# A change to a kernel

A Trainium2 kernel in Tile. Each change is traced through the code before it is run; then its result is given, and at the end why.

## The inputs

From the reference program:

~~~python
D_MODEL = 1024
BATCH = 1
SEQ = 256
DEPTH = 2
HEAD_DIM = 64
N_HEADS_A = D_MODEL // (2 * HEAD_DIM)
N_HEADS_B = D_MODEL // (2 * HEAD_DIM)
N_KV_B = N_HEADS_B // 4
N_HEADS_C = D_MODEL // HEAD_DIM
WINDOW_B = 128
DILATION_PAIRS = ((128, 1), (512, 4), (2048, 16))
BLOCK = 128
D_FF = 4 * D_MODEL
EPS = 1e-6
EVEN_IN_WIDTH = 3 * N_HEADS_A * HEAD_DIM + N_HEADS_B * HEAD_DIM + 2 * N_KV_B * HEAD_DIM
EVEN_MIX_WIDTH = (N_HEADS_A + N_HEADS_B) * HEAD_DIM
ODD_IN_WIDTH = 3 * N_HEADS_C * HEAD_DIM + N_HEADS_C
ODD_MIX_WIDTH = N_HEADS_C * HEAD_DIM
N_MIXERS = 2
N_ML_LAYERS = (DEPTH + 1) // 2
N_NSA_LAYERS = DEPTH // 2
RMS_EPS = 1e-6
LN_EPS = 1e-6
NEG_INF = -1e30
ML_INNER = 2 * D_MODEL
ML_HEADS = 4
ML_DH = ML_INNER // ML_HEADS
ML_CONV = 4
ML_QKV_BLK = 4
ML_NBLK = ML_INNER // ML_QKV_BLK
ML_CHUNK = 64
NSA_HEADS = 16
NSA_GROUPS = 4
NSA_HPG = NSA_HEADS // NSA_GROUPS
NSA_DK = 64
NSA_DV = 64
NSA_INNER = NSA_HEADS * NSA_DV
ROPE_DIM = NSA_DK // 4
CMP_BLOCK = 32
def setup_inputs(seed=0):
    out = dict(first_inputs(seed))
    for name, value in second_inputs(seed + 1).items():
        if name != "x":
            out[name + "_2"] = value
    return out
def setup_inputs(seed=0):
    import zlib
    import numpy as np
    out = dict(_drawn_inputs(seed))
    spreads = {}
    factors = {'g_mix': 3.781,
     'a_q_gain': 8.0,
     'a_k_gain': 8.0,
     'b_q_gain': 8.0,
     'b_k_gain': 8.0,
     'c_q_gain': 8.0,
     'c_k_gain': 8.0,
     'ml_norm_2': 3.593,
     'ml_conv_b_2': 3.734,
     'ml_ln_w_2': 8.0,
     'ml_skip_2': 8.0,
     'nsa_norm_2': 8.0,
     'nsa_b_gate_2': 29.739,
     'nsa_cmp_pe_2': 8.0,
     'final_norm_2': 25.84,
     'b_sinks': 38.913}
    for name, (base, spread) in spreads.items():
        noise = np.random.default_rng([zlib.crc32(name.encode()), seed]).standard_normal(out[name].shape)
        drawn = base * np.exp(spread * noise) if base else spread * noise
        out[name] = __import__('jax').numpy.asarray(drawn.astype(out[name].dtype))
    for name, factor in factors.items():
        out[name] = (out[name] * factor).astype(out[name].dtype)
    return out
~~~

## The kernel

This version passes the check below. Parts that the changes do not touch are left out, as marked.

~~~python
from contextlib import ExitStack
import numpy as np
import concourse.bass as bass
import concourse.tile as tile
from concourse import mybir
F32 = mybir.dt.float32
F32R = mybir.dt.float32r
I32 = mybir.dt.int32
AF = mybir.ActivationFunctionType
ALU = mybir.AluOpType
AX = mybir.AxisListType
PE = mybir.EngineType.PE
P = 128
T = 256
KT = 8
EPS = 1e-6
# ... lines 17 to 23 stand in the diff
PSUM = dict(s=2, t=2, o=1)
class Cols:
    def __init__(self, **widths):
        self.at, n = {}, 0
        for k, w in widths.items():
            self.at[k] = (n, w)
            n += w
        self.n = n
    def __call__(self, t, k):
        o, w = self.at[k]
        return t[:, o:o + w]
    def fill(self, arrays):
        out = np.zeros((P, self.n), np.float32)
        for k, a in arrays.items():
            o, w = self.at[k]
            a = np.asarray(a, np.float32).reshape(a.shape[0], -1)
            assert a.shape[1] == w, (k, a.shape, w)
            out[:a.shape[0], o:o + w] = a
        return out
VEC = Cols(g=48, hg=6, sink=8, bf=1, cw=64, cb=16, lnw=16, skip=16, bif=8, bg=48, pe=32)
CST = Cols(ident=128, causal=256, mlmask=256, gmask=32, gsum=8, cc=32, ss=32, cmp=30, any=2, rmask=8,
           sel=16)
MLW = Cols(wq=64, wk=64, wv=64, wqr=256, wif=1536)
class Builder:
    def __init__(self, tc, aps):
        self.tc, self.nc, self.d = tc, tc.nc, aps
# ... lines 50 to 55 stand in the diff
        with self.tc.tile_pool(name="warm", bufs=1) as pool:
            z = pool.tile([P, 512], F32, name="zero", tag="zero")
            nc.vector.memset(z, 0.0)
            ps = self.pa.tile([P, 512], F32, name="t", tag="t", bufs=PSUM["t"])
            for i in range(WARM):
                nc.tensor.matmul(ps, z[:, :P], z, start=i == 0, stop=i == WARM - 1)
        for c in range(2):
            w, hi, lo = self.chunk_tiles()
# ... lines 64 to 71 left out
            self.ready.append((hi, lo))
# ... lines 73 to 77 left out
    def cut(self, w, hi, lo, s):
        self.nc.scalar.activation(hi[:, s], w[:, s], AF.Copy)
        self.nc.vector.tensor_tensor(lo[:, s], w[:, s], hi[:, s].bitcast(F32), op=ALU.subtract)
    def prepare(self):
# ... lines 82 to 86 left out
        if self.chunk_no in RAW:
            self.ready.append(w)
        else:
            for s in (slice(0, 1024), slice(1024, 2048)):
                self.cut(w, hi, lo, s)
            self.ready.append((hi, lo))
        self.chunk_no += 1
    def chunk(self):
        while len(self.ready) <= AHEAD and self.chunk_no < self.chunks:
            self.prepare()
        return self.ready.pop(0)
    def split(self, hi, lo, src):
        self.nc.scalar.activation(hi, src, AF.Copy)
        self.nc.vector.tensor_tensor(lo, src, hi.bitcast(F32), op=ALU.subtract)
    def gemm_tok(self, n=512, spare=False):
        nc = self.nc
        if spare:
            ps = [self.pa.tile([P, 512], F32, name="s", tag="s", bufs=PSUM["s"]) for _ in range(2)]
        else:
            ps = [self.pg.tile([P, 512], F32, name="g", tag="g") for _ in range(2)]
        per = 2048 // n
        for c in range(KT // per):
            hi, lo = self.chunk()
            for k in range(per):
                kt = c * per + k
                sl = slice(k * n, k * n + n)
                for b in range(2):
                    xh = self.xh[:, kt, b * P:(b + 1) * P]
                    xl = self.xl[:, kt, b * P:(b + 1) * P]
                    nc.tensor.matmul(ps[b][:, :n], xh, hi[:, sl], start=kt == 0, stop=False)
                    nc.tensor.matmul(ps[b][:, :n], xh, lo[:, sl], start=False, stop=False)
                    nc.tensor.matmul(ps[b][:, :n], xl, hi[:, sl], start=False, stop=kt == KT - 1)
        return [p[:, :n] for p in ps]
    def gemm_small(self, hi, lo, n):
        nc = self.nc
        o = self.pg.tile([P, 512], F32, name="g", tag="g")[:n, :T]
        for kt in range(KT):
            nc.tensor.matmul(o, hi[:, kt], self.xh[:, kt], start=kt == 0, stop=False)
            nc.tensor.matmul(o, hi[:, kt], self.xl[:, kt], start=False, stop=False)
            nc.tensor.matmul(o, lo[:, kt], self.xh[:, kt], start=False, stop=kt == KT - 1)
        return o
    def bank(self):
        return {"ps": self.pg.tile([P, 2, T], F32, name="g", tag="g"), "new": True}
    def bank_add(self, bank, w, blk, acts, last):
        nc = self.nc
        hi, lo = w
        for i, (ah, al) in enumerate(acts):
            for j in range(2):
                s = slice((blk + 2 * i + j) * P, (blk + 2 * i + j + 1) * P)
                o = bank["ps"][:, j]
                nc.tensor.matmul(o, hi[:, s], ah, start=bank["new"], stop=False)
# ... lines 138 to 151 stand in the diff
        t = self.small.tile([P, n], F32, name="rs_t", tag=f"rs_t{n}", bufs=2)
        nc.vector.tensor_scalar(t.bitcast(I32), v.bitcast(I32), 1, None, op0=ALU.logical_shift_right)
        nc.vector.tensor_scalar(y.bitcast(I32), t.bitcast(I32), -1.0, float(0x5F3759DF),
                                op0=ALU.mult, op1=ALU.add)
        for c in (3.0, 12.0, 768.0):
            if n > 2:
                nc.vector.tensor_tensor(t, y, y, op=ALU.mult)
                nc.vector.tensor_tensor(t, t, v, op=ALU.mult)
# ... lines 160 to 163 left out
            nc.vector.scalar_tensor_tensor(y, t, c, y, op0=ALU.subtract, op1=ALU.mult)
        nc.vector.tensor_scalar(y, y, -1.0 / 8192.0, None, op0=ALU.mult)
    def norm_tile(self, kt, gi):
        nc = self.nc
        x = self.xT[:, kt]
        g = VEC(self.vec, "g")[:, gi * KT + kt:gi * KT + kt + 1]
        nc.scalar.activation(self.xh[:, kt], x, AF.Copy, scale=g)
        nc.vector.scalar_tensor_tensor(self.xl[:, kt], x, g, self.xh[:, kt].bitcast(F32),
                                       op0=ALU.mult, op1=ALU.subtract)
    def norm_square(self, kt):
# ... lines 174 to 178 left out
        else:
            sq = self.small.tile([P, T], F32, name="sq", tag="sq", bufs=2)
            nc.scalar.activation(sq, x, AF.Square)
            nc.vector.tensor_tensor(self.acc, self.acc, sq, op=ALU.add)
    def norm_end(self, kind, tag="t"):
        nc = self.nc
        ps = self.pa.tile([P, 512], F32, name=tag, tag=tag, bufs=PSUM[tag])
# ... lines 186 to 189 left out
        nc.vector.tensor_scalar(v, ps[:, :2], 1.0 / 1024.0, EPS, op0=ALU.mult, op1=ALU.add)
# ... lines 191 to 195 left out
    def rstd_row(self, scale=1.0):
        nc = self.nc
        ps = self.pa.tile([P, 512], F32, name="t", tag="t", bufs=PSUM["t"])
        for b in range(2):
            nc.tensor.matmul(ps[:, b * P:(b + 1) * P], self.rstd[:, b:b + 1].to_broadcast([P, P]),
                             self.ident, start=True, stop=True)
        row = self.small.tile([P, T], F32, name="row", tag="row", bufs=2)
        nc.scalar.activation(row, ps[:, :T], AF.Copy, scale=scale)
        return row
    def residual(self, n0, ps, gi, row=None, last=True):
        nc = self.nc
        x = self.xT[:, n0:n0 + 2]
        if row is not None:
            t = self.small.tile([P, 2, T], F32, name="res", tag="res", bufs=1)
            nc.vector.tensor_tensor(t, ps, row.unsqueeze(1).to_broadcast([P, 2, T]), op=ALU.mult)
            ps = t
        nc.vector.tensor_tensor(x, ps, x, op=ALU.add)
        if not last:
            return
        for kt in (n0, n0 + 1):
            if gi is not None:
# ... lines 217 to 231 stand in the diff
            hh = pool.tile([P, 32, T], F32R, name="hh", tag="hh", bufs=1)
            hl = pool.tile([P, 32, T], F32R, name="hl", tag="hl", bufs=1)
            for n in range(16):
                ps = self.gemm_feat()
                r = pool.tile([P, 2, T], F32, name="relu", tag="relu")
                s = pool.tile([P, 2, T], F32, name="rsq", tag="rsq")
                nc.scalar.activation(r, ps, AF.Relu)
                nc.vector.tensor_tensor(s, r, r, op=ALU.mult)
                self.split(hh[:, 2 * n:2 * n + 2], hl[:, 2 * n:2 * n + 2], s)
# ... lines 241 to 244 left out
            for n in range(4):
                b = self.bank()
                for c in range(4):
                    acts = [(hh[:, 8 * c + k], hl[:, 8 * c + k]) for k in range(8)]
                    self.bank_add(b, self.chunk(), 0, acts, c == 3)
                self.residual(2 * n, b["ps"], gi_next, row)
    def tok_evac(self, pool, ps, tag, sq=None, width=512, bufs=1):
        nc = self.nc
        t = pool.tile([P, 2, width], F32, name=tag, tag=tag, bufs=bufs)
        for b in range(2):
            nc.scalar.activation(t[:, b], ps[b], AF.Copy, scale=self.rstd[:, b:b + 1])
            if sq is not None:
                ss, nh = sq
                s = pool.tile([P, width], F32, name="hsq", tag="hsq", bufs=2)
                nc.scalar.activation(s[:, :nh * 64], ps[b][:, :nh * 64], AF.Square, scale=self.rstd[:, b:b + 1])
                nc.vector.tensor_reduce(ss[:, b], s[:, :nh * 64].rearrange("p (h d) -> p h d", d=64),
                                        axis=AX.X, op=ALU.add)
        return t
    def head_norm(self, pool, ss, tiles):
# ... lines 264 to 267 left out
        nc.vector.tensor_scalar(v, ss.rearrange("p b h -> p (b h)"), 1.0 / 64.0, EPS, op0=ALU.mult, op1=ALU.add)
        self.rsqrt(r.rearrange("p b h -> p (b h)"), v)
        h0 = 0
        for t, nh in tiles:
            for b in range(2):
                x = t[:, b, :nh * 64].rearrange("p (h d) -> p h d", d=64)
                nc.vector.tensor_tensor(x, x, r[:, b, h0:h0 + nh].unsqueeze(2).to_broadcast([P, nh, 64]),
                                        op=ALU.mult)
            h0 += nh
    def transposed(self, t, c0, n):
        nc = self.nc
        ps = self.pa.tile([P, 2, T], F32, name="t", tag="t", bufs=PSUM["t"])
        for i in range(n):
            for b in range(2):
                nc.tensor.transpose(ps[:, i, b * P:(b + 1) * P], t[:, b, c0 + i * P:c0 + (i + 1) * P], self.ident)
        return ps[:, :n]
    def to_feat(self, dst, t, c0, scale=None):
        ps = self.transposed(t, c0, dst.shape[1])
        self.nc.scalar.activation(dst, ps, AF.Copy, scale=1.0 if scale is None else scale)
    def stack_queries(self, dst, t, c0):
        nc = self.nc
        ps = self.transposed(t, c0, dst.shape[1])
        for e in range(2):
            own, other = slice(64 * e, 64 * e + 64), slice(64 - 64 * e, 128 - 64 * e)
            nc.scalar.activation(dst[own, :, e], ps[own], AF.Copy)
            nc.vector.tensor_tensor(dst[other, :, e], ps[own], dst[own, :, e].bitcast(F32), op=ALU.subtract)
    def stack_keys(self, dst, t, c0, scale):
        nc = self.nc
        ps = self.transposed(t, c0, dst.shape[1])
        for e in range(2):
            own = slice(64 * e, 64 * e + 64)
            sc = scale if isinstance(scale, float) else scale[own]
            for o in (e, 1 - e):
                nc.scalar.activation(dst[64 * o:64 * o + 64, :, e, o], ps[own], AF.Copy, scale=sc)
            for o in range(2):
                nc.vector.scalar_tensor_tensor(dst[64 - 64 * o:128 - 64 * o, :, e, o], ps[own], sc,
                                               dst[own, :, e, e].bitcast(F32), op0=ALU.mult, op1=ALU.subtract)
    def softmax(self, pool, srcs, table, gate=None, nsink=None, sink=None):
        nc = self.nc
        n = len(srcs)
        Ls = [pool.tile([P, 384], F32, name="L", tag="L", bufs=4) for _ in srcs]
# ... lines 309 to 312 left out
        for i, b, c, tb in blocks:
            nc.vector.tensor_tensor_reduce(Ls[i][:, c], srcs[i][b], table[:, tb], op0=ALU.add, op1=ALU.min, scale=-1.0,
                                           scalar=BIG if nsink is None else nsink, accum_out=nm[:, b, i:i + 1])
        for i, b, c, tb in blocks:
            nc.scalar.activation(Ls[i][:, c], Ls[i][:, c], AF.Exp, bias=nm[:, b, i:i + 1], scale=-1.0,
                                 accum_out=den[:, b, i:i + 1])
        if sink is not None:
            es = pool.tile([P, 2, 1], F32, name="es", tag="es", bufs=4)
            nc.scalar.activation(es, nm, AF.Exp, bias=sink, scale=1.0)
            nc.vector.tensor_tensor(den, den, es, op=ALU.add)
        inv = pool.tile([P, 2, n], F32, name="inv", tag="inv", bufs=4)
        nc.vector.reciprocal(inv, den)
        if gate is not None:
            nc.vector.tensor_tensor(inv, inv, gate, op=ALU.mult)
        for i, b, c, tb in blocks:
            if gate is not None and b:
                nc.scalar.activation(Ls[i][:, c], Ls[i][:, c], AF.Copy, scale=inv[:, b, i:i + 1])
# ... lines 330 to 332 left out
    def weights_T(self, pool, L):
        nc = self.nc
        ps = self.pa.tile([P, 512], F32, name="t", tag="t", bufs=PSUM["t"])
        for i in range(3):
            nc.tensor.transpose(ps[:, i * P:(i + 1) * P], L[:, i * P:(i + 1) * P], self.ident)
# ... lines 338 to 340 left out
    def scores(self, q, ks, extra=None):
        nc = self.nc
        s = self.pa.tile([P, 512], F32, name="s", tag="s", bufs=PSUM["s"])
        for c, t0, w in ((0, 0, P), (P, P, 2 * P)):
            for i, k in enumerate(ks):
                nc.tensor.matmul(s[:, c:c + w], q[:, t0:t0 + P], k[:, :w], start=c == 0 and i == 0,
                                 stop=extra is None and c > 0 and i == len(ks) - 1)
        if extra is not None:
# ... lines 349 to 354 left out
    def causal_heads(self, pool, qk, v, vcol, tables, yh, yl, npair, extra=None, sinks=None):
        def weights(h):
# ... lines 357 to 360 left out
            if sinks is not None:
# ... lines 362 to 364 left out
        for p in range(npair):
            o = self.pa.tile([P, 512], F32, name="o", tag="o", bufs=PSUM["o"])
            for e in range(2):
                h = 2 * p + e
                if h + LEAD < 2 * npair:
                    ahead.append(weights(h + LEAD))
                pt = self.weights_T(pool, ahead.pop(0))
                self.pv(o, 64 * e, pt, v, vcol(p, e), True, True)
            self.split(yh[:, p], yl[:, p], o[:, :T])
    def layer0(self):
        nc, tc = self.nc, self.tc
        hg = VEC(self.vec, "hg")
        with tc.tile_pool(name="l0", bufs=2) as pool:
# ... lines 378 to 383 left out
            sink = VEC(self.vec, "sink")
# ... lines 385 to 387 left out
            yh = pool.tile([P, 8, T], F32R, name="yh", tag="yh", bufs=1)
            yl = pool.tile([P, 8, T], F32R, name="yl", tag="yl", bufs=1)
# ... lines 390 to 419 left out
            self.out_proj([(yh[:, i], yl[:, i]) for i in range(4, 8)], True, 1)
    def layer1(self):
        nc, tc = self.nc, self.tc
        hg = VEC(self.vec, "hg")
        with tc.tile_pool(name="l1", bufs=2) as pool:
            wf = pool.tile([P, KT, 16], F32, name="wf", tag="wf", bufs=1)
            nc.gpsimd.dma_start(out=wf, in_=self.d["wf"])
            wfh = pool.tile([P, KT, 16], F32R, name="wfh", tag="wfh", bufs=1)
            wfl = pool.tile([P, KT, 16], F32R, name="wfl", tag="wfl", bufs=1)
            self.split(wfh, wfl, wf)
            gk = pool.tile([P, 1], F32, name="gk1", tag="gk1", bufs=1)
            nc.vector.scalar_tensor_tensor(gk, hg[:, 4:5], 0.125, hg[:, 5:6], op0=ALU.mult, op1=ALU.mult)
            yh = pool.tile([P, 8, T], F32R, name="yh", tag="yh", bufs=1)
            yl = pool.tile([P, 8, T], F32R, name="yl", tag="yl", bufs=1)
            negc = pool.tile([48, 384], F32R, name="negc", tag="negc", bufs=1)
            nc.vector.memset(negc.bitcast(F32), 0.0)
            causal = CST(self.cst, "causal")
            def forget():
# ... lines 438 to 440 left out
                a = pool.tile([16, T], F32, name="fa", tag="fa", bufs=1)
                nc.vector.tensor_tensor(f, o, row[:16], op=ALU.mult)
                nc.vector.tensor_scalar(f, f, VEC(self.vec, "bf")[:16], None, op0=ALU.add)
                self.log_sigmoid(f, a)
                one = pool.tile([16, T], F32, name="fone", tag="fone", bufs=1)
                nc.vector.memset(one, 1.0)
                c = pool.tile([16, T], F32, name="fc", tag="fc", bufs=1)
                nc.vector.tensor_tensor_scan(c, one, f, 0.0, op0=ALU.mult, op1=ALU.add)
                for a, w in ((0, P), (P, T)):
                    nc.scalar.activation(negc[:16, a:a + w], c[:, :w], AF.Copy, scale=-1.0)
                    nc.vector.scalar_tensor_tensor(negc[32:48, a:a + w], c[:, :w], -1.0, negc[:16, a:a + w].bitcast(F32),
                                                   op0=ALU.mult, op1=ALU.subtract)
            def extra(h0):
                return lambda h: (self.selr[:, h0 + h:h0 + h + 1].to_broadcast([48, P]), negc)
            for g in range(2):
# ... lines 456 to 466 left out
                for p in (0, 2):
                    qst.append(pool.tile([P, 2, 2, T], F32R, name="qst", tag=f"qst{p}", bufs=1))
                    self.stack_queries(qst[-1], q, p * P)
                    kst.append(pool.tile([P, 2, 2, 2, T], F32R, name="kst", tag=f"kst{p}", bufs=1))
                    self.stack_keys(kst[-1], k, p * P, gk)
                self.causal_heads(pool, lambda p, e: (qst[p // 2][:, p % 2, e],
                                                      [kst[p // 2][:, p % 2, e, o] for o in range(2)]), v,
                                  lambda p, e: (2 * p + e) * 64, lambda h: causal,
                                  yh[:, 4 * g:], yl[:, 4 * g:], 4, extra=extra(8 * g))
            self.out_proj([(yh[:, i], yl[:, i]) for i in range(4)], False)
            self.out_proj([(yh[:, i], yl[:, i]) for i in range(4, 8)], True, 3)
    def log_sigmoid(self, f, a):
        nc = self.nc
        nc.vector.scalar_tensor_tensor(a, f, -1.0, f, op0=ALU.mult, op1=ALU.min)
        nc.scalar.activation(a, a, AF.Exp)
        nc.scalar.activation(a, a, AF.Ln, bias=1.0)
        nc.vector.scalar_tensor_tensor(f, f, 0.0, a, op0=ALU.min, op1=ALU.subtract)
    def mlstm_fold(self):
        nc, tc = self.nc, self.tc
        with tc.tile_pool(name="mlw", bufs=1) as tmp:
# ... lines 487 to 491 left out
            for s, nm in enumerate(("wq", "wk", "wv")):
                w = MLW(mlw, nm).rearrange("p (x i) -> p (x i)", i=4)
                tv = t.rearrange("p (xi c) -> p xi c", c=8)
                nc.vector.tensor_tensor(tv, w.unsqueeze(2).to_broadcast([P, 64, 8]),
                                        wif[:, s].rearrange("p x i c -> p (x i) c"), op=ALU.mult)
                dst = (self.W8[:, 0], w3, self.W8[:, 1])[s]
                nc.vector.tensor_reduce(dst, t.rearrange("p (x i c) -> p x c i", i=4, c=8),
                                        axis=AX.X, op=ALU.add)
            nc.vector.tensor_tensor(self.W8[:, 0], self.W8[:, 0], w3, op=ALU.add)
            tv = t[:, :256].rearrange("p (xi j) -> p xi j", j=4)
            nc.vector.tensor_tensor(tv, MLW(mlw, "wk").unsqueeze(2).to_broadcast([P, 64, 4]),
                                    MLW(mlw, "wqr").rearrange("p (xi j) -> p xi j", j=4), op=ALU.mult)
            nc.vector.tensor_reduce(self.G, t[:, :256].rearrange("p (x i j) -> p x j i", i=4, j=4),
                                    axis=AX.X, op=ALU.add)
    def mlstm(self):
        nc, tc = self.nc, self.tc
        vec, cst = self.vec, self.cst
        G, W8 = self.G, self.W8
        with tc.tile_pool(name="ml", bufs=2) as pool:
            cw = pool.tile([P, 64], F32, name="cw", tag="cw", bufs=1)
            cb = pool.tile([P, 16], F32, name="cb", tag="cb", bufs=1)
            nc.vector.tensor_scalar(cw, VEC(vec, "cw"), 0.5, None, op0=ALU.mult)
            nc.vector.tensor_scalar(cb, VEC(vec, "cb"), 0.5, None, op0=ALU.mult)
# ... lines 515 to 519 left out
            gps = self.pa.tile([P, T], F32, name="o", tag="o", bufs=PSUM["o"])
            gsb = pool.tile([P, T], F32, name="gsb", tag="gsb", bufs=1)
            nc.vector.memset(gsb, 0.0)
            def z_tiles(n, ps=None):
                ps = self.gemm_feat() if ps is None else ps
                z = zs[:, 2 * n:2 * n + 2]
                nc.vector.tensor_tensor(z, ps, row2.unsqueeze(1).to_broadcast([P, 2, T]), op=ALU.mult)
                u = pool.tile([P, 2, T], F32, name="zu", tag="zu", bufs=1)
                nc.scalar.activation(u, z, AF.Tanh)
                nc.vector.scalar_tensor_tensor(z.rearrange("p j t -> p (j t)"), u.rearrange("p j t -> p (j t)"), 1.0,
                                               z.rearrange("p j t -> p (j t)"), op0=ALU.add, op1=ALU.mult)
            def x_tiles(n, ps):
                xi = pool.tile([P, 2, T + 3], F32, name="xi", tag="xi", bufs=2)
                nc.vector.memset(xi[:, :, :3], 0.0)
                nc.vector.tensor_tensor(xi[:, :, 3:], ps, row.unsqueeze(1).to_broadcast([P, 2, T]), op=ALU.mult)
# ... lines 535 to 539 left out
                for j in range(2):
                    f = 2 * n + j
                    nc.scalar.activation(c[:, j], xi[:, j, 3:], AF.Identity, scale=cwv[:, f, 3:4], bias=cb[:, f:f + 1])
                for k in range(3):
                    for j in range(2):
                        nc.vector.scalar_tensor_tensor(c[:, j], xi[:, j, k:k + T], cwv[:, 2 * n + j, k:k + 1], c[:, j],
                                                       op0=ALU.mult, op1=ALU.add)
                nc.scalar.activation(uf, cf, AF.Tanh)
                nc.vector.scalar_tensor_tensor(xc[:, 2 * n:2 * n + 2].rearrange("p j t -> p (j t)"), uf, 1.0, cf,
                                               op0=ALU.add, op1=ALU.mult)
                def products():
                    vps = self.pa.tile([P, 2, T], F32, name="s", tag="s", bufs=PSUM["s"])
# ... lines 552 to 555 left out
                    for i in range(4):
                        f = 2 * n + i // 2
                        src = xi[:, i // 2, 3:] if i % 2 else xc[:, f]
                        nc.tensor.matmul(gps[32 * i:32 * i + 8], W8[:, i % 2, f], src, start=n == 0, stop=n == 7)
                    nc.scalar.activation(v[:, :, 2 * n * P:(2 * n + 2) * P], vps, AF.Copy)
# ... lines 561 to 567 left out
            order = [n for m in range(4) for n in (2 * m, 2 * m + 1, None)]
            with tc.manual_schedule(engines={PE}):
                between = {i: {} for i in range(14)}
                between[1][2] = [lambda: self.norm_end("rsqrt")]
                between[2][1] = [factor]
                ps = []
                for i, n in enumerate(order):
                    ps.append((n, self.gemm_feat(between[i])))
                    if i < 2:
                        continue
                    for n, p in ps:
# ... lines 579 to 629 stand in the diff
                        f = 4 * h + 2 * n + j
                        bd = pool.tile([P, P], F32, name="bd", tag="bd", bufs=2)
                        nc.vector.tensor_tensor(bd.rearrange("p (m i) -> p m i", i=4),
                                                CST(cst, "gmask").unsqueeze(2).to_broadcast([P, 32, 4]),
# ... lines 634 to 639 stand in the diff
                w = pool.tile([P, 384], F32, name="mw", tag="mw", bufs=2)
                nc.vector.scalar_tensor_tensor(w[:, :T], mp[:, :T], ec[:, 0, h:h + 1], mlm,
                                               op0=ALU.subtract, op1=ALU.max)
# ... lines 643 to 648 stand in the diff
                for k in range(4):
# ... lines 650 to 655 stand in the diff
                ag = pool.tile([P, 2, 2], F32, name="lag", tag="lag", bufs=2)
                for b in range(2):
                    tag = "so"[b]
                    np_ = self.pa.tile([P, 512], F32, name=tag, tag=tag, bufs=PSUM[tag])
                    for s in range(b + 1):
                        pw = w[:, b * P:(b + 1) * P] if s == 0 else w[:, T:]
                        nc.tensor.matmul(np_, pw, v[:, s, h * 512:(h + 1) * 512], start=s == 0, stop=s == b)
                    for s in range(b + 1):
# ... lines 664 to 667 left out
                    nps.append(np_)
# ... lines 669 to 671 left out
                nc.vector.tensor_tensor(st[:, 0], st[:, 0], floor[:, :, h], op=ALU.max)
                nc.vector.reciprocal(st[:, 1], st[:, 0])
                nc.vector.tensor_tensor(st[:, 2], st[:, 1], st[:, 1], op=ALU.mult)
                nc.vector.tensor_tensor(st[:, 3], st[:, 2], ag[:, :, 1], op=ALU.mult)
                nc.vector.tensor_scalar(st[:, 3], st[:, 3], EPS, None, op0=ALU.add)
                self.rsqrt(st[:, 4], st[:, 3])
                nc.vector.tensor_tensor(st[:, 4], st[:, 4], st[:, 1], op=ALU.mult)
                nc.vector.scalar_tensor_tensor(st[:, 5], ag[:, :, 0], -1.0, st[:, 4], op0=ALU.mult, op1=ALU.mult)
                hn = []
                for b in range(2):
# ... lines 682 to 687 stand in the diff
                        f = 4 * h + 2 * n + j
                        for b in range(2):
                            nc.tensor.transpose(tp[:, j, b * P:(b + 1) * P],
                                                hn[b][:, (2 * n + j) * P:(2 * n + j + 1) * P], self.ident)
# ... lines 692 to 710 stand in the diff
        with tc.tile_pool(name="nsa", bufs=2) as pool, ExitStack() as stack:
            tmp = stack.enter_context(tc.tile_pool(name="cmp", bufs=1))
            wgr = tmp.tile([P, KT * 48 + 256], F32, name="wgr", tag="wgr", bufs=1)
            nc.gpsimd.dma_start(out=wgr, in_=self.d["wg"])
            w2 = wgr[:, KT * 48:].rearrange("p (s c) -> p s c", s=2)
            wgh = tmp.tile([P, KT, 48], F32R, name="wgh", tag="wgh", bufs=1)
            wgl = tmp.tile([P, KT, 48], F32R, name="wgl", tag="wgl", bufs=1)
            self.split(wgh, wgl, wgr[:, :KT * 48].rearrange("p (k c) -> p k c", k=KT))
            cc = CST(cst, "cc").rearrange("p (b c) -> p b c", b=2)
            sn = CST(cst, "ss").rearrange("p (b c) -> p b c", b=2)
            def rope(dst, src, nh, b):
# ... lines 722 to 725 left out
                nc.vector.tensor_tensor(a[:, :nh], s3[:, :, :16], cc[:, b].unsqueeze(1).to_broadcast([P, nh, 16]),
                                        op=ALU.mult)
                nc.vector.tensor_tensor(t[:, :nh, :8], s3[:, :, 8:16],
                                        sn[:, b, :8].unsqueeze(1).to_broadcast([P, nh, 8]), op=ALU.mult)
                nc.vector.tensor_tensor(t[:, :nh, 8:], s3[:, :, :8],
                                        sn[:, b, 8:].unsqueeze(1).to_broadcast([P, nh, 8]), op=ALU.mult)
                nc.vector.tensor_tensor(d3[:, :, :16], a[:, :nh], t[:, :nh], op=ALU.add)
            kst = pool.tile([P, 2, 2, 2, 2, T], F32R, name="kst", tag="kst", bufs=1)
            kv = []
            for s in range(2):
# ... lines 736 to 742 left out
                kv.append(t)
            E = tmp.tile([P, 2, 5, P], F32, name="E", tag="E", bufs=1)
            nc.vector.memset(E[:, :, 4], 0.0)
            nc.vector.tensor_copy(E[:, :, 4, :16], VEC(vec, "pe").rearrange("p (s k) -> p s k", s=2))
# ... lines 747 to 751 left out
            for s in range(2):
                ps = self.gemm_feat()
# ... lines 754 to 763 left out
            def compress():
                for s in range(2):
                    w1 = self.chunk()
                    hp = self.pa.tile([P, 512], F32, name="s", tag="s", bufs=PSUM["s"])
# ... lines 768 to 773 left out
                    nc.vector.tensor_scalar(hc, hp[:, :60], 0.5, pb, op0=ALU.mult, op1=ALU.add)
                    hu = tmp.tile([P, 60], F32, name="hu", tag="hu", bufs=2)
                    nc.scalar.activation(hu, hc, AF.Tanh)
                    nc.vector.scalar_tensor_tensor(hc, hu, 1.0, hc, op0=ALU.add, op1=ALU.mult)
                    op = self.pa.tile([P, 512], F32, name="t", tag="t", bufs=PSUM["t"])
                    if s == 0:
                        nc.tensor.matmul(op[:, :60], w2[:, 0], hc, start=True, stop=True)
                        opv = op[:, :60].rearrange("p (i e c) -> p i e c", e=2, c=15)
                        for e in range(2):
                            nc.scalar.activation(kcT[64 * e:64 * e + 64, :, e], opv[64 * e:64 * e + 64, :, e],
                                                 AF.Copy, scale=0.125)
                        continue
                    for g in range(2):
# ... lines 787 to 793 left out
                        for i in range(4):
                            for e in range(2):
                                m = CST(cst, "rmask")[:, 2 * i + e:2 * i + e + 1]
                                nc.scalar.activation(vcb[:, g, i, 64 * e:64 * e + 64], op[:, 64 * g:64 * g + 64],
                                                     AF.Copy, scale=m)
            gsb = pool.tile([48, T], F32, name="ngs", tag="ngs", bufs=1)
            nc.scalar.activation(gsb, self.gemm_small(wgh, wgl, 48), AF.Copy)
            gt = self.pa.tile([P, 2, 48], F32, name="t", tag="t", bufs=PSUM["t"])
            for b in range(2):
                nc.tensor.transpose(gt[:, b], gsb[:, b * P:(b + 1) * P], self.ident[:48, :48])
            gate = pool.tile([P, 2, 3, 16], F32, name="gate", tag="gate", bufs=1)
            for b in range(2):
                gb = gate[:, b].rearrange("p r h -> p (r h)")
                nc.vector.scalar_tensor_tensor(gb, gt[:, b], self.rstd[:, b:b + 1], VEC(vec, "bg"),
                                               op0=ALU.mult, op1=ALU.add)
            gf = gate.rearrange("p b r h -> p (b r h)")
            nc.scalar.activation(gf, gf, AF.Exp, scale=-1.0)
            nc.vector.tensor_scalar(gf, gf, 1.0, None, op0=ALU.add)
            nc.vector.reciprocal(gf, gf)
            anyc = CST(cst, "any")
            for b in range(2):
                nc.vector.tensor_scalar(gate[:, b, 0], gate[:, b, 0], anyc[:, b:b + 1], None, op0=ALU.mult)
            yh = pool.tile([P, 8, T], F32R, name="yh", tag="yh", bufs=1)
            yl = pool.tile([P, 8, T], F32R, name="yl", tag="yl", bufs=1)
            causal = CST(cst, "causal")
            cmpm = CST(cst, "cmp").rearrange("p (b c) -> p b c", b=2)
            def zproj(n):
                ps = self.gemm_feat()
                z = pool.tile([P, 2, T], F32, name="nz", tag="nz", bufs=1)
                nc.vector.tensor_tensor(z, ps, row2.unsqueeze(1).to_broadcast([P, 2, T]), op=ALU.mult)
                u = pool.tile([P, 2, T], F32, name="zu", tag="zu", bufs=1)
                nc.scalar.activation(u, z, AF.Tanh)
                nc.vector.scalar_tensor_tensor(z.rearrange("p j t -> p (j t)"), u.rearrange("p j t -> p (j t)"), 1.0,
                                               z.rearrange("p j t -> p (j t)"), op0=ALU.add, op1=ALU.mult)
                return z
            def queries(g):
# ... lines 830 to 832 left out
                for b in range(2):
                    nc.scalar.activation(q[:, b], ps[b], AF.Copy, scale=self.rstd[:, b:b + 1])
                    nc.scalar.activation(qr[:, b], ps[b], AF.Copy, scale=self.rstd[:, b:b + 1])
# ... lines 836 to 838 left out
                for p in (0, 2):
                    qs = pool.tile([P, 2, 2, T], F32R, name="qst", tag=f"qst{p}", bufs=1)
                    self.stack_queries(qs, qr, p * P)
                    qst.append(qs)
                    self.to_feat(qT[:, p:p + 2], q, p * P)
                return qT, qst
            def compressed(g, qT):
                cs = self.pa.tile([P, 2, 4, 30], F32, name="s", tag="s", bufs=PSUM["s"])
# ... lines 847 to 852 left out
                for b in range(2):
                    nc.vector.tensor_tensor(x[:, b, :, :15], cs[:, b].rearrange("p i (e c) -> p (i e) c", c=15),
                                            cmpm[:, b].unsqueeze(1).to_broadcast([P, 8, 15]), op=ALU.add)
                m = pool.tile([P, 16], F32, name="cm", tag="cm", bufs=1)
                nc.vector.tensor_reduce(m, xv, axis=AX.X, op=ALU.max)
                nc.vector.tensor_tensor(xv, xv, m.unsqueeze(2).to_broadcast([P, 16, 15]), op=ALU.subtract)
                nc.scalar.activation(xv, xv, AF.Exp)
                den = pool.tile([P, 16], F32, name="cd", tag="cd", bufs=1)
                nc.vector.tensor_reduce(den, xv, axis=AX.X, op=ALU.add)
# ... lines 862 to 864 left out
                nc.vector.tensor_tensor(xv, xv, den.unsqueeze(2).to_broadcast([P, 16, 15]), op=ALU.mult)
                tp = self.pa.tile([P, 512], F32, name="t", tag="t", bufs=PSUM["t"])
                for b in range(2):
                    nc.tensor.transpose(tp[:, b * P:(b + 1) * P], x[:, b].rearrange("p h c -> p (h c)"), self.ident)
# ... lines 869 to 901 left out
            def gated(p, z):
                nc.vector.tensor_tensor(z, osb[:, p], z, op=ALU.mult)
                self.split(yh[:, p], yl[:, p], z)
# ... lines 905 to 919 left out
    def finish(self, pool, yh, yl):
# ... lines 921 to 932 left out
        for n in range(2):
            hi, lo = self.chunk()
            for b in range(2):
                tok, x = slice(b * P, b * P + P), out[b][:, n]
                last = n == 1 and b == 1
# ... lines 938 to 967 left out
    def build(self, upto=99):
        nc, tc = self.nc, self.tc
        with tc.tile_pool(name="keep", bufs=1) as keep, \
# ... lines 971 to 973 left out
                tc.tile_pool(name="pa", bufs=1, space=bass.MemoryType.PSUM) as self.pa:
            self.vec = keep.tile([P, VEC.n], F32, name="vec", tag="vec")
            self.cst = keep.tile([P, CST.n], F32, name="cst", tag="cst")
            self.xT = keep.tile([P, KT, T], F32, name="xT", tag="xT")
            self.xh = keep.tile([P, KT, T], F32R, name="xh", tag="xh")
            self.xl = keep.tile([P, KT, T], F32R, name="xl", tag="xl")
# ... lines 980 to 988 left out
            steps = [self.layer0, lambda: self.mlp(2), self.layer1, lambda: self.mlp(4), self.mlstm, self.nsa]
# ... lines 990 to 997 left out
    return np.take(a, order, axis=axis).reshape(s)
# ... lines 999 to 1015 left out
def layout(i):
# ... lines 1017 to 1047 left out
    vec = VEC.fill(dict(
# ... lines 1049 to 1055 left out
        bif=allp(f["ml_b_if_2"][0]),
# ... lines 1057 to 1077 left out
    gsum = np.zeros((P, 8))
# ... lines 1079 to 1081 left out
    cst = CST.fill(dict(
        ident=np.eye(P), causal=np.where(ok, 0.0, -BIG), mlmask=np.concatenate([diagT, np.zeros((P, P))], 1),
# ... lines 1084 to 1115 left out
~~~

## The check

Each version is built for the chip and then run in the instruction-level simulator with its race detector on. The run must end, and the outputs must be finite and agree with the reference within bounds. A version can fail by a data race, a semaphore race, a deadlock, NaN or inf, wrong values, a read of memory that it has not written, or a refusal by the build. The simulator fills memory that was never written with NaN and refuses most reads of bytes that still belong to an earlier tile. Tile gives a tile its slot at its first write; tiles of one tag take their slots in the order in which the code first writes them, while other ready work may be reordered; a deadlock over slots is found when the kernel is built. The race detector takes semaphore waits and drains, with what follows from them, as order. Queue order serves between TensorE's matmuls and transposes, except in the row-tile case below; on another engine it does not order a compute instruction's write after an earlier compute instruction's read, whatever the distance. It also counts as data races, when nothing orders them, two engines on one PSUM bank and 32-partition quadrant, reads included; two matmuls from different row tiles of one tiling mode into one bank and quadrant; and two Pool instructions in which different Q7 cores both read or both write the same 16 partitions, the cores being counted from each operand's start partition. A wait on an engine's compute instruction covers its earlier compute instructions. Most reads of SBUF or PSUM bytes last written under another tensor's name are refused, padding included.

## Change 1, to the kernel above

~~~diff
--- before.py
+++ after.py
@@ -17,7 +17,9 @@
 BIG = 1e30
 AHEAD = 2
 LEAD = 1
-LAG = (2, 2)
+LAG = (2, 4)
+FILL = ((1, 2, 1, 6), (1, 2, 1, 6), (0, 0, 1, 14), (0, 0, 0, 12))
+START = ((4, 0), (4, 6))
 WARM = 3
 TAPS = 0
 RAW = (125, 126)
@@ -50,6 +52,7 @@
         self.chunk_no = 0
         self.chunks = aps["w"].shape[0]
         self.ready = []
+        self.work = []
     def begin(self):
         nc = self.nc
         nc.sync.dma_start(out=self.vec, in_=self.d["vec"])
@@ -138,14 +141,22 @@
                 bank["new"] = False
                 nc.tensor.matmul(o, hi[:, s], al, start=False, stop=False)
                 nc.tensor.matmul(o, lo[:, s], ah, start=False, stop=last and j == 1 and i == len(acts) - 1)
-    def gemm_feat(self, between={}):
+    def feat_steps(self, done):
         b = self.bank()
         w = self.chunk()
         for k in range(KT):
+            self.bank_add(b, w, 2 * k, [(self.xh[:, k], self.xl[:, k])], k == KT - 1)
+            if k == KT - 1:
+                done(b["ps"])
+            yield
+    def gemm_feat(self, between={}):
+        ps = []
+        steps = self.feat_steps(ps.append)
+        for k in range(KT):
             for f in between.get(k, ()):
                 f()
-            self.bank_add(b, w, 2 * k, [(self.xh[:, k], self.xl[:, k])], k == KT - 1)
-        return b["ps"]
+            next(steps)
+        return ps[0]
     def rsqrt(self, y, v):
         nc = self.nc
         n = v.shape[-1]
@@ -217,15 +228,28 @@
                 self.norm_tile(kt, gi)
         for kt in (n0, n0 + 1):
             self.norm_square(kt)
-    def out_proj(self, acts, last, gi=None):
+    def out_steps(self, acts, last, gi=None):
+        n = len(acts)
         for q in range(2):
             banks = [self.bank() for _ in range(2)]
-            for k in range(0, len(acts), 4):
-                w = self.chunk()
-                for i in range(2):
-                    self.bank_add(banks[i], w, 8 * i, acts[k:k + 4], k + 4 == len(acts))
-            for i in range(2):
-                self.residual(4 * q + 2 * i, banks[i]["ps"], gi, None, last)
+            for k in range(n):
+                if k % 4 == 0:
+                    w = self.chunk()
+                    order = [(k + j, i, j) for i in range(2) for j in range(4)]
+                for kk, i, j in order[2 * (k % 4):2 * (k % 4) + 2]:
+                    self.bank_add(banks[i], w, 8 * i + 2 * j, [acts[kk]], kk == n - 1)
+                    if kk == n - 1:
+                        self.residual(4 * q + 2 * i, banks[i]["ps"], gi, None, last)
+                    yield
+    def out_proj(self, acts, last, gi=None):
+        for _ in self.out_steps(acts, last, gi):
+            pass
+    def fill(self, n=1 << 30):
+        while n and self.work:
+            if next(self.work[0], self) is self:
+                self.work.pop(0)
+            else:
+                n -= 1
     def mlp(self, gi_next):
         nc, tc = self.nc, self.tc
         with tc.tile_pool(name="mlp", bufs=2) as pool:
@@ -579,51 +603,10 @@
                         if n is None:
                             z_tiles(i // 3, p)
                         else:
-                            at = max(order.index(n) + LAG[0], 3), LAG[1]
+                            at = max((order.index(n) + LAG[0], LAG[1]), START[n] if n < 2 else (0, 0))
                             between[at[0]].setdefault(at[1], []).append(x_tiles(n, p))
                     ps = []
-                for i in (12, 13):
-                    for k in sorted(between[i]):
-                        for f in between[i][k]:
-                            f()
-            gt = pool.tile([P, 2, 8], F32, name="gt", tag="gt", bufs=1)
-            for i in range(4):
-                nc.scalar.activation(gsb[32 * i:32 * i + 8], gps[32 * i:32 * i + 8], AF.Copy)
-            gq = self.pa.tile([P, 2, 8], F32, name="t", tag="t", bufs=PSUM["t"])
-            for b in range(2):
-                nc.tensor.matmul(gq[:, b], gsb[:, b * P:(b + 1) * P], CST(cst, "gsum"), start=True, stop=True)
-            nc.vector.tensor_tensor(gt, gq, VEC(vec, "bif").unsqueeze(1).to_broadcast([P, 2, 8]), op=ALU.add)
-            ft = pool.tile([P, 2, 4], F32, name="ft", tag="ft", bufs=1)
-            fa = pool.tile([P, 2, 4], F32, name="mfa", tag="mfa", bufs=1)
-            nc.vector.tensor_copy(ft, gt[:, :, 4:])
-            self.log_sigmoid(ft, fa)
-            gp = self.pa.tile([P, 512], F32, name="t", tag="t", bufs=PSUM["t"])
-            for b in range(2):
-                nc.tensor.transpose(gp[:4, b * P:(b + 1) * P], gt[:, b, :4], self.ident)
-                nc.tensor.transpose(gp[:4, T + b * P:T + (b + 1) * P], ft[:, b], self.ident)
-            gr = pool.tile([4, 2, T], F32, name="gr", tag="gr", bufs=1)
-            nc.scalar.activation(gr.rearrange("p a t -> p (a t)"), gp[:4], AF.Copy)
-            one = pool.tile([4, T], F32, name="mone", tag="mone", bufs=1)
-            nc.vector.memset(one, 1.0)
-            bc = pool.tile([4, T], F32, name="mb", tag="mb", bufs=1)
-            nc.vector.tensor_tensor_scan(bc, one, gr[:, 1], 0.0, op0=ALU.mult, op1=ALU.add)
-            er = pool.tile([4, T], F32, name="me", tag="me", bufs=1)
-            nc.vector.tensor_tensor(er, gr[:, 0], bc, op=ALU.subtract)
-            mr = pool.tile([4, T], F32, name="mm", tag="mm", bufs=1)
-            nc.vector.tensor_tensor_scan(mr, one, er, 0.0, op0=ALU.mult, op1=ALU.max)
-            mrow = pool.tile([4, T], F32, name="mrow", tag="mrow", bufs=1)
-            nc.vector.tensor_tensor(mrow, bc, mr, op=ALU.add)
-            cp = self.pa.tile([P, 2, 2, 4], F32, name="t", tag="t", bufs=PSUM["t"])
-            for b in range(2):
-                nc.tensor.transpose(cp[:, 0, b], er[:, b * P:(b + 1) * P], self.ident[:4, :4])
-                nc.tensor.transpose(cp[:, 1, b], mrow[:, b * P:(b + 1) * P], self.ident[:4, :4])
-            ec = pool.tile([P, 2, 4], F32, name="ec", tag="ec", bufs=1)
-            nc.vector.tensor_copy(ec, cp[:, 0])
-            floor = pool.tile([P, 2, 4], F32, name="floor", tag="floor", bufs=1)
-            nc.scalar.activation(floor, cp[:, 1], AF.Exp, scale=-1.0)
-            mlm = CST(cst, "mlmask")
-            ys = []
-            for h in range(4):
+            def keys(h):
                 for n in range(2):
                     kps = self.pa.tile([P, 2, T], F32, name="s", tag="s", bufs=PSUM["s"])
                     for j in range(2):
@@ -634,6 +617,7 @@
                                                 G[:, f].unsqueeze(1).to_broadcast([P, 32, 4]), op=ALU.mult)
                         nc.tensor.matmul(kps[:, j], bd, xc[:, f], start=True, stop=True)
                     nc.scalar.activation(yk[:, 2 * n:2 * n + 2], kps, AF.Copy)
+            def decay(h):
                 mp = self.pa.tile([P, 512], F32, name="s", tag="s", bufs=PSUM["s"])
                 nc.tensor.matmul(mp[:, :T], self.ident[:4, h:h + 1].to_broadcast([4, P]), mr,
                                  start=True, stop=True)
@@ -643,6 +627,8 @@
                 nc.vector.scalar_tensor_tensor(w[:, T:], mp[:, P:T], ec[:, 1, h:h + 1], mlm[:, :P],
                                                op0=ALU.subtract, op1=ALU.max)
                 nc.scalar.activation(w, w, AF.Exp, scale=-1.0)
+                return w
+            def weigh(h, w):
                 sp = self.pa.tile([P, 512], F32, name="s", tag="s", bufs=PSUM["s"])
                 for k in range(4):
                     nc.tensor.matmul(sp[:, :T], yk[:, k, :P], xc[:, 4 * h + k], start=k == 0, stop=k == 3)
@@ -650,6 +636,7 @@
                     nc.tensor.matmul(sp[:, T:384], yk[:, k, P:], xc[:, 4 * h + k, P:],
                                      start=k == 0, stop=k == 3)
                 nc.vector.tensor_tensor(w, sp[:, :384], w, op=ALU.mult)
+            def values(h, w):
                 nps = []
                 dp = self.pa.tile([P, 512], F32, name="t", tag="t", bufs=PSUM["t"])
                 bn = pool.tile([P, 2, 6], F32, name="lbn", tag="lbn", bufs=2)
@@ -682,6 +669,8 @@
                     x = pool.tile([P, 512], F32, name="hn", tag="hn", bufs=2)
                     nc.scalar.activation(x, nps[b], AF.Identity, scale=st[:, 4, b:b + 1], bias=st[:, 5, b:b + 1])
                     hn.append(x)
+                return hn
+            def heads_out(h, hn):
                 for n in range(2):
                     tp = self.pa.tile([P, 2, T], F32, name="t", tag="t", bufs=PSUM["t"])
                     for j in range(2):
@@ -692,19 +681,87 @@
                         nc.scalar.activation(xc[:, f], xc[:, f], AF.Copy, scale=VEC(vec, "skip")[:, f:f + 1])
                         nc.vector.scalar_tensor_tensor(xc[:, f], tp[:, j], VEC(vec, "lnw")[:, f:f + 1], xc[:, f],
                                                        op0=ALU.mult, op1=ALU.add)
-            for n in range(4, 8):
-                z_tiles(n)
-            for g in range(2):
-                yh, yl = self.xh, self.xl
-                if g:
-                    yh = pool.tile([P, 8, T], F32R, name="yh", tag="yh", bufs=1)
-                    yl = pool.tile([P, 8, T], F32R, name="yl", tag="yl", bufs=1)
-                for n in range(4):
-                    f = 8 * g + 2 * n
+            def gated(h, yh, yl):
+                for n in range(2):
+                    f = 4 * h + 2 * n
+                    o = f % 8
                     z = zs[:, f:f + 2]
                     nc.vector.tensor_tensor(z, z, xc[:, f:f + 2], op=ALU.mult)
-                    self.split(yh[:, 2 * n:2 * n + 2], yl[:, 2 * n:2 * n + 2], z)
-                self.out_proj([(yh[:, i], yl[:, i]) for i in range(8)], g == 1, 5)
+                    self.split(yh[:, o:o + 2], yl[:, o:o + 2], z)
+            mlm = CST(cst, "mlmask")
+            with tc.manual_schedule(engines={PE}):
+                self.work = [self.feat_steps(lambda ps, n=n: z_tiles(n, ps)) for n in range(4, 8)]
+                keys(0)
+                for i in (12, 13):
+                    for k in sorted(between[i]):
+                        self.fill(3)
+                        for f in between[i][k]:
+                            f()
+                gt = pool.tile([P, 2, 8], F32, name="gt", tag="gt", bufs=1)
+                for i in range(4):
+                    nc.scalar.activation(gsb[32 * i:32 * i + 8], gps[32 * i:32 * i + 8], AF.Copy)
+                self.fill(1)
+                gq = self.pa.tile([P, 2, 8], F32, name="t", tag="t", bufs=PSUM["t"])
+                for b in range(2):
+                    nc.tensor.matmul(gq[:, b], gsb[:, b * P:(b + 1) * P], CST(cst, "gsum"), start=True, stop=True)
+                nc.vector.tensor_tensor(gt, gq, VEC(vec, "bif").unsqueeze(1).to_broadcast([P, 2, 8]), op=ALU.add)
+                ft = pool.tile([P, 2, 4], F32, name="ft", tag="ft", bufs=1)
+                fa = pool.tile([P, 2, 4], F32, name="mfa", tag="mfa", bufs=1)
+                nc.vector.tensor_copy(ft, gt[:, :, 4:])
+                self.log_sigmoid(ft, fa)
+                self.fill(3)
+                gp = self.pa.tile([P, 512], F32, name="t", tag="t", bufs=PSUM["t"])
+                for b in range(2):
+                    nc.tensor.transpose(gp[:4, b * P:(b + 1) * P], gt[:, b, :4], self.ident)
+                    nc.tensor.transpose(gp[:4, T + b * P:T + (b + 1) * P], ft[:, b], self.ident)
+                gr = pool.tile([4, 2, T], F32, name="gr", tag="gr", bufs=1)
+                nc.scalar.activation(gr.rearrange("p a t -> p (a t)"), gp[:4], AF.Copy)
+                one = pool.tile([4, T], F32, name="mone", tag="mone", bufs=1)
+                nc.vector.memset(one, 1.0)
+                bc = pool.tile([4, T], F32, name="mb", tag="mb", bufs=1)
+                nc.vector.tensor_tensor_scan(bc, one, gr[:, 1], 0.0, op0=ALU.mult, op1=ALU.add)
+                er = pool.tile([4, T], F32, name="me", tag="me", bufs=1)
+                nc.vector.tensor_tensor(er, gr[:, 0], bc, op=ALU.subtract)
+                mr = pool.tile([4, T], F32, name="mm", tag="mm", bufs=1)
+                nc.vector.tensor_tensor_scan(mr, one, er, 0.0, op0=ALU.mult, op1=ALU.max)
+                mrow = pool.tile([4, T], F32, name="mrow", tag="mrow", bufs=1)
+                nc.vector.tensor_tensor(mrow, bc, mr, op=ALU.add)
+                self.fill(3)
+                cp = self.pa.tile([P, 2, 2, 4], F32, name="t", tag="t", bufs=PSUM["t"])
+                for b in range(2):
+                    nc.tensor.transpose(cp[:, 0, b], er[:, b * P:(b + 1) * P], self.ident[:4, :4])
+                    nc.tensor.transpose(cp[:, 1, b], mrow[:, b * P:(b + 1) * P], self.ident[:4, :4])
+                ec = pool.tile([P, 2, 4], F32, name="ec", tag="ec", bufs=1)
+                nc.vector.tensor_copy(ec, cp[:, 0])
+                floor = pool.tile([P, 2, 4], F32, name="floor", tag="floor", bufs=1)
+                nc.scalar.activation(floor, cp[:, 1], AF.Exp, scale=-1.0)
+                w = decay(0)
+                self.fill(1)
+                weigh(0, w)
+                yh = pool.tile([P, 8, T], F32R, name="yh", tag="yh", bufs=1)
+                yl = pool.tile([P, 8, T], F32R, name="yl", tag="yl", bufs=1)
+                for h in range(4):
+                    f = FILL[h]
+                    if h < 3:
+                        keys(h + 1)
+                    self.fill(f[0])
+                    hn = values(h, w)
+                    self.fill(f[1])
+                    if h < 3:
+                        w = decay(h + 1)
+                        self.fill(f[2])
+                        weigh(h + 1, w)
+                    self.fill(f[3])
+                    heads_out(h, hn)
+                    if h == 1:
+                        self.fill()
+                        gated(0, self.xh, self.xl)
+                        gated(1, self.xh, self.xl)
+                        self.work = [self.out_steps([(self.xh[:, i], self.xl[:, i]) for i in range(8)], False),
+                                     self.out_steps([(yh[:, i], yl[:, i]) for i in range(8)], True, 5)]
+                    if h > 1:
+                        gated(h, yh, yl)
+                self.fill()
     def nsa(self):
         nc, tc = self.nc, self.tc
         vec, cst = self.vec, self.cst
~~~

### Trace

1. Hunks in order.
- Constants: `LAG` (2,2) becomes (2,4); `FILL` and `START` are new.
- `self.work = []`.
- `gemm_feat` becomes generator `feat_steps` plus a driver; tag `g`.
- `out_proj` becomes `out_steps` plus a driver, and `fill` is added; tags `g`, `xT`, `xh`, `xl`.
- - `mlstm`: new placement `at` for `products`; the head loop is split into `keys`, `decay`, `weigh`, `values`, `heads_out`, and the body of the `for g in range(2)` loop becomes `gated`; a second `manual_schedule` on PE interleaves `fill`. Tags `s`, `t`, `o`, `g`, `xi`, `mw`, `hn`, `yh`, `yl`.

2. `feat_steps`. For k = 0..7 it calls `bank_add(b, w, 2 * k, ...)` as before, and at k = 7 `done(b["ps"])` runs before the yield. `gemm_feat` makes eight `next` calls, so `ps[0]` exists at the return. One difference is that `self.chunk()` now runs after any `between[0]` functions. The only printed key-0 entry is `products(0)`, whose printed lines take no chunk. Lines 552 to 555 are left out. Weight order therefore holds on the printed lines.

3. `out_steps`. With n = 8, `order` is rebuilt at k = 0 and k = 4 as i=0, j=0..3, then i=1, j=0..3, with `kk = base + j`.
- k = 0 does bank 0 with acts 0,1 and blocks 0,2; k = 1 does acts 2,3 and blocks 4,6; k = 2 and 3 do bank 1 with blocks 8..14.
- k = 4 does acts 4,5; k = 5 does acts 6,7, where `kk == 7` sets the last stop and runs the residual; k = 7 does the same for bank 1.
- The old call passed blk 8*i with four acts, giving blocks `8*i + 2*idx + j`: the same.
- With n = 4 the last act comes at k = 1 and k = 3.

Two yields per k give 16 per q and 32 per generator. `bank["new"]` still starts only the first matmul of each bank. The Trainium skill's PSUM page says that matmul clears the whole bank's bits, so the j = 1 half overwrites, then adds. Interleaved groups lie in other banks.

4. Can the earlier residual overwrite acts still to be read? With `last` true it runs `norm_tile`, which writes `self.xh[:, kt]`. The printed `out_proj` callers use `yh`/`yl` from a pool. The generator reading `self.xh` has `last` False, so `residual` stops at `if not last: return`. Closed.

5. `at`. `order` is [0,1,None,2,3,None,4,5,None,6,7,None], so the indices of 0..7 are 0,1,3,4,6,7,9,10. That gives n=0 (4,0); n=1 (4,6); n=2 (5,4); n=3 (6,4); n=4 (8,4); n=5 (9,4); n=6 (11,4); n=7 (12,4). Registration happens at the end of trips 2,2,3,4,6,7,9,10, always before the trip that consumes it. `gps` runs from `start=n == 0` to `stop=n == 7` in increasing n.

6. Does `xi`, with `bufs=2`, deadlock? `x_tiles(0)` and `x_tiles(1)` take both slots after trip 2. `x_tiles(2)`, emitted after trip 3, needs the slot of `xi(0)`, whose last reader `products(0)` now comes later, at (4,0). So `nc.vector.memset(xi[:, :, :3], 0.0)` waits for PE work written after it.

What must PE pass first? Only trip 3's matmuls. Those need a `g` bank freed by the multiply of `x_tiles(0)` and a chunk already prepared; neither depends on `xi(2)`. At (4,0) `products(0)` precedes even trip 4's bank and chunk, and reads `xi(0)`, `xc` and `W8`, all written earlier. Its `vps` slot is evacuated by ScalarE. No path leads back to the memset, and the slot is given only at the first write.

Middle trip: `x_tiles(3)`, after trip 4, needs `xi(1)`, released by (4,6). `x_tiles(4)`, after trip 6, needs `xi(2)`, released at (5,4). Last: `x_tiles(7)`, after trip 10, needs `xi(5)`, released at (9,4). There is no cycle.

7. The `g` banks. Trips 0..2 hold three banks before any evacuation, so there are at least three; 2+2+1 banks in `pa` leave at most three of eight. Trip 6 needs bank 3, released by the delayed `x_tiles(2)`, which follows (4,0). In the second block one feat bank or two out banks are live, and their evacuations do not await later matmuls. Fine.

8. `fill` counts. Four feat generators give 32 yields. `between[12]` has one key and `between[13]` none, so 3; then 1, 3, 3, 1, totalling 11. Head 0 adds 1+2+1+6, making 21; head 1 makes 31; `self.fill()` drains the last before `gated(0, self.xh, self.xl)` overwrites the operand. So every reader of the old `xh` is traced before the write, and `z_tiles(4..7)` are all emitted.

Then `out_steps` begins: head 2 gives 0+0+1+14 = 15; head 3 gives 12 (f[2] is skipped since h < 3 fails), total 27. Is `yh` read before `gated(2)` and `gated(3)` write it? The first generator has 32 yields, so 27 never reaches the second; the final `self.fill()` comes after `gated(3, yh, yl)`. Reads of `yh` follow its writes.

9. `gated` indices: h = 0 gives o = 0,2; h = 1 gives 4,6; h = 2 has f = 8,10 and o = 0,2; h = 3 has f = 12,14 and o = 4,6. All eight tiles of each operand are written.

10. Head order. `keys(h+1)` overwrites `yk` after `weigh(h)` has read it, and `weigh(h+1)` follows. `mw` has two buffers: `decay(h+1)` reuses that of w(h-1), whose last reader is `values(h-1)`. `hn` pairs are freed by `heads_out(h-1)` before `values(h)`. `heads_out(h)` changes `xc[4h..]` only after `weigh(h)`. `keys(0)` before `products(7)` only reads `xc[0..3]`.

Tag `s` with two slots: `values` holds one (np_0), `mp` takes the other, and `sp` takes whichever frees first. `mp` frees on VectorE work needing `ec` and `mlm`; np_0 frees on the statistics chain. Neither awaits later PE work. Tag `o`: `gps` is drained into `gsb` before np_1.

11. Names. `mr`, `ec`, `floor`, `mlm` are bound before the first `decay` or `values` call. `ys` disappears; no printed line uses it. Operands, engines and tile shapes are those of the old lines, with no new tags.

12. The riskiest access is the `memset` of `xi(2)`, now written before the last reader of `xi(0)`; `START`'s (4, 0) entry closes it, as step 6 shows. Next is the second generator's read of `yh`, closed by 27 < 32. The chunk order stays z 4..7, then the two projections. No fault was found; the forecast is a pass, with residual doubt on the slot schedule.

Verdict before the run: it passes the check (chance of passing: 87 in 100).

### Result

The version passed the check.

## Why change 1 passed

A near version read memory that it had not written, or went out of bounds:

~~~text
RuntimeError: Attempt to read data for psum tensor o_6663 (id: 183) accessed memory that's potentially conflicting with
  - o_4342 (line 388, 
~~~

From that version to this one:

~~~diff
--- before.py
+++ after.py
@@ -152,7 +152,9 @@
     def gemm_feat(self, between={}):
         ps = []
-        for k, _ in enumerate(self.feat_steps(ps.append), 1):
+        steps = self.feat_steps(ps.append)
+        for k in range(KT):
             for f in between.get(k, ()):
                 f()
+            next(steps)
         return ps[0]
     def rsqrt(self, y, v):
~~~

The most fragile point is the new driver of `feat_steps`. `START = ((4, 0), (4, 6))` files `products(0)` under `between[4][0]`, and only `products(0)` issues the `start=n == 0` matmuls on `gps`. In the passing version `for k in range(KT):` begins at 0 and calls the functions of `between.get(k, ())` before `next(steps)`, so key 0 runs.

The near version iterated `enumerate(self.feat_steps(ps.append), 1)`: k runs from 1 to 8, each time after a step. Keys 1 to 7 still fell before step k, but key 0 was never looked up. `products(0)` was dropped without an error, and `products(1)` became the first writer of `gps`, with `start` false.

A matmul without `first_mm` adds where `has_written` is set (PSUM page), so it reads what the bank held. `gps` is an `o` tile in the one slot of that tag, used before by other `o` tiles; the message names `o_6663` against the earlier `o_4342`. That `o_6663` is `gps` and the reader that matmul is likely, since the message names no instruction. The rule that decides is the checker's refusal of bytes of an earlier tile.

On a chip. No chip run of this version is shown, and a pass in the simulator leaves that open.

The trace in hindsight. The forecast was right. Steps 2, 5 and 6 decided it: step 2 picks out `products(0)` as the only printed key-0 entry, step 5 ties `gps` to its `start=n == 0`, and step 6 has it run at (4,0). The recount agrees: placements (4,0) to (12,4), 11, 21 and 31 of 32 yields, then 15 and 27 of 32. The closing step ranks the reuse of `xi` first, while the near version broke on `gps`, which step 5 closes in one sentence. Steps 2 and 7 touch left-out lines (552 to 555 and the `g` pool). The pass settles the doubt about slots.

To carry over. When a loop that runs callbacks by index is rewritten around a generator, check that the first index is still looked up before the first step, above all if the callback there holds an accumulation's only `start` matmul.
